# A change to a kernel

A Trainium2 kernel in raw Bass. Each change is traced through the code before it is run; then its result is given, and at the end why.

## The inputs

From the reference program:

~~~python
D_MODEL = 1024
BATCH = 1
SEQ = 256
DEPTH = 1
HEAD_DIM = 64
N_DIFF_HEADS = D_MODEL // 2 // (2 * HEAD_DIM)
DIFF_WIDTH = N_DIFF_HEADS * 2 * HEAD_DIM
N_DIL_HEADS = D_MODEL // 2 // HEAD_DIM
DIL_WIDTH = N_DIL_HEADS * HEAD_DIM
MIX_WIDTH = DIFF_WIDTH + DIL_WIDTH
DIL_PATTERNS = ((128, 1), (512, 4), (2048, 16))
N_BUCKETS = 32
REL_MAX_DIST = 1024
Q_BLOCK = 128
N_EXPERTS = 16
EC_K = 2
D_FF = 256 * ((8 * D_MODEL // 3 + 255) // 256)
NORM_EPS = 1e-6
SUBLN_EPS = 1e-5
NEG = -1e30
DEPTH_2 = 2
GRID_W = 64
CTX_LEN = 256
N_MIXERS = 3
ROPE_THETA = 10000.0
LN_EPS = 1e-5
RMS_EPS = 1e-6
D_FF_2 = 4 * D_MODEL
MLA_HEADS = 8
MLA_Q_RANK = 512
MLA_KV_RANK = 256
MLA_NOPE = 128
MLA_ROPE = 64
MLA_V = 128
NA_HEADS = 16
NA_HEAD_DIM = D_MODEL // NA_HEADS
NA_WIN_ROWS = 8
NA_WIN_COLS = 16
GQA_HEAD_DIM = 128
GQA_Q_HEADS = D_MODEL // GQA_HEAD_DIM
GQA_KV_HEADS = GQA_Q_HEADS // 4
GQA_GROUP = GQA_Q_HEADS // GQA_KV_HEADS
_drawn_inputs = setup_inputs
def setup_inputs(seed=0):
    out = dict(first_inputs(seed))
    for name, value in second_inputs(seed + 1).items():
        if name != "x":
            out[name + "_2"] = value
    return out
def setup_inputs(seed=0):
    import zlib
    import numpy as np
    out = dict(_drawn_inputs(seed))
    spreads = {}
    factors = {'lam_q1': 3.134,
     'lam_q2': 8.0,
     'subln_g': 4.225,
     'norm2_g': 3.586,
     'norm_f_g': 2.85,
     'mla_q_norm_2': 8.0,
     'mla_kv_norm_2': 8.0,
     'na_b_qkv_2': 8.0,
     'na_rpb_2': 8.0}
    for name, (base, spread) in spreads.items():
        noise = np.random.default_rng([zlib.crc32(name.encode()), seed]).standard_normal(out[name].shape)
        drawn = base * np.exp(spread * noise) if base else spread * noise
        out[name] = __import__('jax').numpy.asarray(drawn.astype(out[name].dtype))
    for name, factor in factors.items():
        out[name] = (out[name] * factor).astype(out[name].dtype)
    return out
~~~

## The kernel

This version passes the check below. Parts that the changes do not touch are left out, as marked.

~~~python
from contextlib import ExitStack
import numpy as np
import concourse.bass as bass
from concourse import mybir
F32 = mybir.dt.float32
ALU = mybir.AluOpType
ACT = mybir.ActivationFunctionType
AX = mybir.AxisListType
P = 128
D = 1024
KC = D // P
S = 256
NT = S // P
HD = 64
DIFF_HEADS, DIL_HEADS = 4, 8
HALF_W = D // 2
N_IN = 3 * D
# ... lines 18 to 22 left out
MLA_HEADS, Q_RANK, KV_RANK, NOPE, ROPE = 8, 512, 256, 128, 64
NA_HEADS, NA_ROWS, NA_COLS, GRID_W = 16, 8, 16, 64
RPB_W = 2 * NA_COLS - 1
# ... lines 26 to 30 left out
REL = 2 * S - 1
WIN = 3 * P
ADA_W = N_IN // 8
NA_WIN = 5 * RPB_W + GRID_W
C_ID, C_FLIP, C_MASK, C_ROPE, C_IOTA, C_ALL = 0, 128, 256, 512, 768, 800
V_ADA, V_N1, V_N2, V_C, V_SUB, V_QN, V_KVN, V_BQKV, V_ALL = 0, 96, 104, 112, 128, 129, 133, 135, 159
def shape_constants():
# ... lines 38 to 55 left out
    hot = np.zeros((32, 512), np.float32)
    hot[bucket, np.arange(REL)] = 1.0
# ... lines 58 to 61 left out
class Steps:
    def __init__(self, sem, names):
        self.sem, self.names, self.done = sem, list(names), 0
    def __call__(self, name):
        assert self.names[self.done] == name, (self.names[self.done], name)
        self.done += 1
        return 1
    def at(self, name):
        return self.names.index(name) + 1
class Count:
    def __init__(self, sem):
        self.sem, self.n = sem, 0
# ... lines 74 to 76 left out
class Job:
    def __init__(self, mms, evac, on, last_of=()):
        self.mms, self.evac, self.on, self.last_of = mms, evac, on, last_of
def build(nc, A):
    ctx = ExitStack()
    with nc.Block(no_gpsimd_drain=True) as block, ctx:
        def sem(name):
            return ctx.enter_context(nc.semaphore(name))
        def sb(name, shape, on=None):
            return (on or ctx).enter_context(nc.sbuf_tensor(name, [P] + list(shape), F32))
        ps = ctx.enter_context(nc.psum_tensor("ps", [P, 8, 512], F32))
        ring = sb("ring", [SLOTS, SLOT])
        cst = sb("cst", [C_ALL])
        vcol = sb("vcol", [160])
        x = sb("x", [NT, D])
        modc = sb("modc", [2, 48, 2])
        small = sb("small", [64])
        zeros = sb("zeros", [P])
# ... lines 95 to 99 left out
        scp = sb("scp", [KC, 32])
        ident = cst[:, C_ID:C_ID + P]
        flip = cst[:, C_FLIP:C_FLIP + P]
        slot_loaded = [sem(f"slot{i}_loaded") for i in range(SLOTS)]
        job_done = Count(sem("job_done"))
        job_act = Count(sem("job_act_evac"))
        job_dve = Count(sem("job_dve_evac"))
# ... lines 107 to 118 left out
        released = {}
# ... lines 120 to 128 left out
        class Loop:
            def __init__(self, srcs, turns):
                assert len(srcs) % SLOTS == 0
                self.srcs, self.turns, self.n0, self.used = srcs, turns, len(pieces), {}
                for i in range(len(srcs) * turns):
                    if i < SLOTS:
                        plan(*srcs[i](0))
                    else:
                        loads[len(pieces) % SLOTS] += 1
                        arrival[len(pieces)] = 16 * loads[len(pieces) % SLOTS]
                        pieces.append(None)
            def arrived(self, pe, m, i):
                pe.wait_ge(slot_loaded[(self.n0 + i) % SLOTS], m * (16 * len(self.srcs) // SLOTS) + arrival[self.n0 + i])
                return self.n0 + i
            def uses(self, i, s, value, per_turn):
                self.used[i] = (s, value, per_turn)
            def end(self):
                n = len(self.srcs)
                for i in range(n - SLOTS, n):
                    s, value, per = self.used[i]
                    released[self.n0 + n * (self.turns - 1) + i] = (s, value + (self.turns - 1) * per)
            def feed(self, sp):
                assert fed[0] == self.n0 + SLOTS, (fed[0], self.n0)
                n = len(self.srcs)
                def load(m, i, after, turn):
                    s, value, per = self.used[after]
                    src, cols = self.srcs[i](m)
                    dst = slot(self.n0 + i, cols)
                    if len(src.shape) == 3:
                        dst = dst.rearrange("p (k f) -> p k f", k=src.shape[1])
                    sp.wait_ge(s, turn * per + value)
                    sp.dma_start(dst, src).then_inc(slot_loaded[(self.n0 + i) % SLOTS], 16)
                with sp.Fori(0, self.turns - 1) as m:
                    for i in range(SLOTS, n):
                        load(m, i, i - SLOTS, m)
                    for i in range(SLOTS):
                        load(m + 1, i, n - SLOTS + i, m)
                for i in range(SLOTS, n):
                    load(self.turns - 1, i, i - SLOTS, self.turns - 1)
                fed[0] = self.n0 + n * self.turns
        def slot(n, cols):
            return ring[:, n % SLOTS, 0:cols]
        def feed(sp, limit=None):
            while fed[0] < len(pieces) and (limit is None or fed[0] < limit):
                n = fed[0]
                if pieces[n] is None or (n >= SLOTS and n - SLOTS not in released):
                    return
                if n >= SLOTS:
                    sp.wait_ge(*released[n - SLOTS])
                src, cols = pieces[n]
                dst = slot(n, cols)
                if len(src.shape) == 3:
                    dst = dst.rearrange("p (k f) -> p k f", k=src.shape[1])
                sp.dma_start(dst, src).then_inc(slot_loaded[n % SLOTS], 16)
                fed[0] += 1
        def arrived(pe, n):
            pe.wait_ge(slot_loaded[n % SLOTS], arrival[n])
        class Run:
            def __init__(self, jobs, banks=(0, 1, 2, 3)):
                self.jobs, self.banks = jobs, banks
                self.base = job_done.take(len(jobs))
                self.pos, self.count = [], {"act": 0, "dve": 0}
                self.first = {"act": job_act.take(sum(j.on == "act" for j in jobs)),
                              "dve": job_dve.take(sum(j.on == "dve" for j in jobs))}
                for j in jobs:
                    self.count[j.on] += 1
                    self.pos.append(self.count[j.on])
            def out_of(self, eng, i):
                j = self.jobs[i]
                s = job_act if j.on == "act" else job_dve
                eng.wait_ge(s.sem, self.first[j.on] + self.pos[i])
            def finished(self, eng):
                for on, s in (("act", job_act), ("dve", job_dve)):
                    if self.count[on]:
                        eng.wait_ge(s.sem, self.first[on] + self.count[on])
            def pe(self, pe):
                seen = set()
                for i, j in enumerate(self.jobs):
                    if i >= len(self.banks):
                        self.out_of(pe, i - len(self.banks))
                    bank = ps[:, self.banks[i % len(self.banks)], :]
                    for (rows, lo, hi), lhsT, rhs, start, stop, tr, piece in j.mms:
                        if piece is not None and piece not in seen:
                            arrived(pe, piece)
                            seen.add(piece)
                        if tr:
                            last = nc.tensor.transpose(bank[0:rows, lo:hi], lhsT, rhs)
                        else:
                            last = nc.tensor.matmul(bank[0:rows, lo:hi], lhsT, rhs, start=start, stop=stop)
                    last.then_inc(job_done.sem, 1)
                    for piece in j.last_of:
                        released[piece] = (job_done.sem, self.base + i + 1)
            def ev(self, eng, on):
                for i, j in enumerate(self.jobs):
                    if j.on == on:
# ... lines 224 to 229 stand in the diff
        def to_dve(out, scale=None, bias=None, cols=None):
            def go(bank):
                b = bank if cols is None else bank[:, 0:cols]
                if scale is None and bias is None:
                    return nc.vector.tensor_copy(out, b)
                if bias is None:
                    return nc.vector.tensor_scalar(out, b, scale, None, ALU.mult)
                if scale is None:
                    return nc.vector.tensor_scalar(out, b, bias, None, ALU.add)
                return nc.vector.tensor_scalar(out, b, scale, bias, ALU.mult, ALU.add)
            return go
        def turn(i, out, scale=None, bias=None, cols=None):
            if i % 2 == 0:
                return to_act(out, 1.0 if scale is None else scale, 0.0 if bias is None else bias, cols), "act"
            return to_dve(out, scale, bias, cols), "dve"
        def transposes(n, src, dst, scale=None, bias=None):
            jobs = []
            for c in range(n):
                mms = [((P, t * P, t * P + P), src(t, c), ident, True, True, True, None) for t in range(NT)]
                ev, on = turn(c, dst(c), scale and scale(c), bias and bias(c), S)
                jobs.append(Job(mms, ev, on))
            return jobs
        def vc(i):
            return vcol[:, i:i + 1]
        class Attention:
            def __init__(self, name, units, probs, probsT, fill=None, bank=0):
                self.units, self.probs, self.probsT, self.fill = units, probs, probsT, fill
                self.bank = bank
                n = len(units)
                self.b = {k: c.take(n) for k, c in (("s", score_done), ("m", max_done), ("e", exp_done),
                                                    ("t", probT_done), ("ts", probT_sb), ("pv", pv_done),
                                                    ("o", out_done))}
                self.scaled = 0
            def finished(self, eng):
                eng.wait_ge(out_done.sem, self.b["o"] + len(self.units))
            def pe(self, pe):
                for _ in self.pe_units(pe):
                    pass
            def pe_units(self, pe):
                def scores(u):
                    if u >= 2:
                        pe.wait_ge(exp_done.sem, self.b["e"] + u - 1)
                    for lo, hi, lhsT, rhs, start, stop in self.units[u]["scores"]:
                        last = nc.tensor.matmul(ps[:, self.bank + u % 2, lo:hi], lhsT, rhs, start=start, stop=stop,
                                                skip_group_check=True)
                    last.then_inc(score_done.sem, 1)
                def turn_over(u):
# ... lines 277 to 280 left out
                    for t in range(nt):
                        for c in range(nk):
                            col = (c * nt + t) * P
                            last = nc.tensor.transpose(ps[:, self.bank + 2, col:col + P],
                                                       self.probs[:, u % 2, (t * nk + c) * P:(t * nk + c + 1) * P], ident)
                    last.then_inc(probT_done.sem, 1)
                def times_values(u):
# ... lines 288 to 291 left out
                    for t in range(nt):
                        for c in range(nk):
# ... lines 294 to 296 left out
                            last = nc.tensor.matmul(ps[:, self.bank + 3, o:o + v.shape[1]], self.probsT[:, u % 2, col:col + P],
# ... lines 298 to 310 left out
            def act(self, act):
                for u, unit in enumerate(self.units):
# ... lines 313 to 318 left out
                    for t in range(unit["nt"]):
                        last = nc.scalar.activation(self.probs[:, u % 2, t * w:t * w + w], ps[:, self.bank + u % 2, t * w:t * w + w],
                                                    ACT.Exp, bias=small[:, 2 * (u % 4) + t:2 * (u % 4) + t + 1],
                                                    accum_out=small[:, 8 + 2 * (u % 4) + t:9 + 2 * (u % 4) + t])
                    last.then_inc(exp_done.sem, 1)
            def dve(self, dve, own, tally):
# ... lines 325 to 332 left out
                def results(u):
# ... lines 334 to 336 left out
                    for t in range(unit["nt"]):
                        out = unit["out"](t)
                        o = 256 * (u % 2) + t * P
                        part = ps[:, self.bank + 3, o:o + out.shape[1]]
# ... lines 341 to 347 left out
                for u, unit in enumerate(self.units):
# ... lines 349 to 354 left out
                    nc.vector.tensor_copy(self.probsT[:, u % 2, :], ps[:, self.bank + 2, :]).then_inc(probT_sb.sem, 1)
# ... lines 356 to 378 left out
        def rms_names(n):
            return [f"sq{i}" for i in range(n)] + ["sd"]
        def rms_act(act, acts, dves, srcs, junk, at):
            for i, src in enumerate(srcs):
                nc.scalar.activation(junk[:, 0:src.shape[1]], src, ACT.Square,
                                     accum_out=small[:, at + i:at + i + 1]).then_inc(acts.sem, acts(f"sq{i}"))
                act.wait_ge(acts.sem, acts.at(f"sq{i}"))
            act.wait_ge(dves.sem, dves.at("var"))
            nc.scalar.activation(small[:, at:at + len(srcs)], small[:, at:at + len(srcs)], ACT.Sqrt)\
              .then_inc(acts.sem, acts("sd"))
        def rms_dve(dve, acts, dves, groups, at):
            n = sum(g[0] for g in groups)
            dve.wait_ge(acts.sem, acts.at(f"sq{n - 1}"))
# ... lines 392 to 396 left out
            last.then_inc(dves.sem, dves("var"))
            dve.wait_ge(acts.sem, acts.at("sd"))
            link(dve, nc.vector.reciprocal(small[:, at:at + n], small[:, at:at + n]))
        def ln_dve(dve, acts, dves, y, gain, shift, stats, which=""):
# ... lines 401 to 404 left out
            var = stats[:, :, 13:14]
            nc.vector.tensor_scalar(small[:, 40:42], var.rearrange("p t o -> p (t o)"), 1e-5, None, ALU.add)\
# ... lines 407 to 417 left out
        def ln_act(act, acts, dves, which=""):
            act.wait_ge(dves.sem, dves.at("ln_var" + which))
            nc.scalar.activation(small[:, 42:44], small[:, 40:42], ACT.Sqrt).then_inc(acts.sem, acts("ln_sd" + which))
        ada_w = A["ada_w_2"]
        ada_ids = [[], []]
        def plan_ada(layer, lo, hi):
            for i in range(lo, hi):
                half, k = divmod(i, KC)
                ada_ids[layer].append(plan(ada_w[layer, k * P:(k + 1) * P, half * N_IN:(half + 1) * N_IN], N_IN))
        def ada_piece(pe, layer, i, base, bank0):
            n = ada_ids[layer][i]
            k = i % KC
            arrived(pe, n)
            for b in range(8):
                j = b % 4
                last = nc.tensor.matmul(ps[32 * j:32 * j + 32, bank0 + b // 4, 0:ADA_W], scp[:, k, :],
                                        slot(n, N_IN)[:, ADA_W * b:ADA_W * b + ADA_W], start=(k == 0), stop=(k == KC - 1))
            last.then_inc(ada_done.sem, 1)
            released[n] = (ada_done.sem, base + i + 1)
        def ada_jobs(layer, half, rows):
            jobs = []
            for b in range(2):
                chunk = 24 * half + 12 * b
                mms = [((P, P * c, P * c + P), rows[:, b, P * c:P * c + P], ident, True, True, True, None) for c in range(3)]
                def ev(bank, chunk=chunk):
                    src = bank[:, 0:ADA_W].rearrange("p (c j s) -> p j c s", c=3, j=4)[:, :, :, 0:2]
                    dst = modc[:, layer, chunk:chunk + 12, :].rearrange("p (j c) s -> p j c s", c=3)
                    add = vcol[:, V_ADA + 48 * layer + chunk:V_ADA + 48 * layer + chunk + 12]\
                        .rearrange("p (j c o) -> p j c o", c=3, o=1).to_broadcast([P, 4, 3, 2])
                    return nc.vector.tensor_tensor(dst, src, add, ALU.add)
                jobs.append(Job(mms, ev, "dve"))
            return jobs
        def mod(layer, which, c, stream):
            return modc[:, layer, which * KC + c, stream:stream + 1]
        w_in = A["w_in"]
        id_in = [plan(w_in[0, k * P:(k + 1) * P, :], N_IN) for k in range(KC)]
        plan_ada(0, 0, 2 * KC)
        w_out = A["w_out"].rearrange("l (k p) f -> l p k f", p=P)
        def plan_square(w):
            where = {}
            for lo, hi in ((0, 3), (3, 6), (6, 8)):
                n = plan(w[:, lo:hi, :], (hi - lo) * D)
                for k in range(lo, hi):
                    where[k] = (n, k - lo)
            return where
        id_out = plan_square(w_out[0])
# ... lines 464 to 471 stand in the diff
        table_dram = nc.dram_tensor("bias_table", [12, 512], F32).ap()
        first = ExitStack()
        h = sb("h", [NT, D], first)
        hT = sb("hT", [KC, S], first)
        early = ExitStack()
        qkT = sb("qkT", [16, S], early)
        vv = sb("vv", [NT, D], early)
        window = sb("window", [12, WIN], early)
        probs = sb("probs", [2, 512], early)
        probsT = sb("probsT", [2, 512], early)
        vrow = sb("vrow", [2, P], early)
        hot = sb("hot", [512], early)
        rel_b = sb("rel_b", [12], early)
# ... lines 485 to 503 stand in the diff
            for n in range(16):
# ... lines 505 to 538 stand in the diff
            sp.dma_start(window[:, :, :], src).then_inc(win_loaded, 16)
# ... lines 540 to 547 stand in the diff
                    ("mla_kv_norm_2", V_KVN, 2), ("na_b_qkv_2", V_BQKV, 24)]
            for name, at, n in rows:
# ... lines 550 to 581 stand in the diff
            dve.wait_ge(a1.sem, a1.at("silu"))
            link(dve, nc.vector.tensor_scalar(small[:, 44:60], small[:, 44:60], 1.0, None, ALU.add))
            link(dve, nc.vector.reciprocal(small[:, 44:60], small[:, 44:60]))
            dve.wait_ge(v1.sem, v1.at("cols"))
            nc.vector.tensor_tensor(scp[:, :, 0:2], vcol[:, V_C:V_C + 16].rearrange("p (s k) -> p k s", s=2),
                                    small[:, 44:60].rearrange("p (s k) -> p k s", s=2), ALU.mult)\
              .then_inc(v1.sem, v1("scp"))
# ... lines 589 to 596 stand in the diff
            for t in range(NT):
                sc.append((t * S, t * S + S, qkT[lo:lo + HD, q, t * P:(t + 1) * P], qkT[lo:lo + HD, k, :], True, False))
                off = P * (1 - t)
                sc.append((t * S, t * S + S, flip, window[:, table, off:off + S], False, True))
            return {"nt": NT, "scores": sc, "v": v, "out": out, "minus": minus}
        mix = h
        units = []
        for hh in range(DIFF_HEADS):
            for s in range(2):
                units.append(unit1(hh, 4 + hh, s, hh, lambda c, hh=hh: vv[:, c, P * hh:P * hh + P],
                                   lambda t, hh=hh: mix[:, t, P * hh:P * hh + P],
                                   small[:, 25:26] if s else None))
        for hh in range(DIL_HEADS):
            units.append(unit1(8 + hh // 2, 12 + hh // 2, hh, DIFF_HEADS + hh,
                               lambda c, hh=hh: vv[:, c, 512 + HD * hh:512 + HD * hh + HD],
                               lambda t, hh=hh: mix[:, t, 512 + HD * hh:512 + HD * hh + HD]))
        ada_base = ada_done.take(16)
        att1 = Attention("a1", units, probs, probsT, fill=lambda pe, u: ada_piece(pe, 0, u, ada_base, 4 + 2 * (u // KC)))
        @block.tensor
# ... lines 616 to 621 stand in the diff
            feed(sp)
        @block.scalar
        def _(act):
            att1.act(act)
        @block.vector
        def _(dve):
            att1.dve(dve, dve_own, dve_count)
        early.close()
        gate_d = A["w_gate"].rearrange("l e k f -> (l e k) f")
        up_d = A["w_up"].rearrange("l e k f -> (l e k) f")
        down_d = A["w_down"].rearrange("l e k f -> (l e k) f")
        PIECES = 24
        def moe_piece(e, i):
            if i < 2 * KC:
                src = (gate_d, up_d)[i % 2]
                return src[bass.ds(e * D + (i // 2) * P, P), :], D_FF
            c = 3 * (i - 2 * KC)
            n = min(3, FCH - c)
            rows = down_d[bass.ds(e * D_FF, D_FF), :].rearrange("(p c) f -> p c f", p=P)
            return rows[:, c:c + n, :], n * D
        def mla_sources():
            dq = A["mla_w_dq_2"].rearrange("l (k p) f -> p (l k) f", p=P)
            uq = A["mla_w_uq_2"].rearrange("l (k p) f -> p (l k) f", p=P)
            return {"dq": [(dq[:, 4 * i:4 * i + 4, :], 4 * Q_RANK) for i in range(2)],
                    "dkv": [(A["mla_w_dkv_2"].rearrange("l (k p) f -> p (l k) f", p=P), KC * (KV_RANK + ROPE))],
                    "uq": [(uq[:, 2 * i:2 * i + 2, :], 2 * MLA_HEADS * (NOPE + ROPE)) for i in range(2)],
                    "ukv": [(A["mla_w_ukv_2"][0, k * P:(k + 1) * P, :], 2 * D) for k in range(2)]}
        def plan_mla(ids, *names):
            for name in names:
                if name == "o":
                    ids["o"] = plan_square(A["mla_w_o_2"].rearrange("l (k p) f -> p (l k) f", p=P))
                else:
                    ids[name] = [plan(*src) for src in mla_sources()[name]]
        GROUPS = D_FF2 // (2 * P)
        def mlp_piece(layer, w, g):
            if w == 1:
                return A["mlp_w1_2"][layer].rearrange("(k p) f -> p k f", p=P)[:, :, bass.ds(g * (2 * P), 2 * P)], KC * 2 * P
            return A["mlp_w2_2"][layer, bass.ds(g * (2 * P), 2 * P), :].rearrange("(k p) f -> p k f", p=P), 2 * D
# ... lines 660 to 670 left out
        for d in range(2):
            for i in range(PIECES):
                pair_at[d, i] = len(pair_srcs)
                pair_srcs.append(lambda m, d=d, i=i: moe_piece(m * 2 + (LEAD + d), i))
                if i in MLP_AFTER:
                    w, g = MLP_AFTER[i]
                    pair_at[d, "mlp", i] = len(pair_srcs)
                    pair_srcs.append(lambda m, w=w, g=2 * d + g: mlp_piece(0, w, m * 4 + g))
# ... lines 679 to 690 left out
        TURN = 4
# ... lines 692 to 704 left out
        sq = view(kTc, 4, 512)[:, 0:2, :]
# ... lines 706 to 714 left out
        junk = view(kTc, 2, D)[:, 1, :]
        scol = sb("scol", [8], mid)
        a2 = Steps(sem("p2_act"), ["row0", "row2", "subsd"] + rms_names(NT) + ["ra"])
        v2 = Steps(sem("p2_dve"), ["row1", "row3", "subvar", "sub", "var", "h", "lmax", "aff", "slot", "sel"])
        def row_out(row, bank, eng):
            src = ps[:, bank, 0:ADA_W]
# ... lines 721 to 724 left out
        def out_jobs():
            jobs = []
            for t in range(NT):
                for half in range(2):
                    mms = [((P, 0, 512), hT[:, k, t * P:(t + 1) * P], sq_at(id_out, k, 512 * half, 512 * half + 512),
                            k == 0, k == KC - 1, False, id_out[k][0]) for k in range(KC)]
                    part = x[:, t, 512 * half:512 * half + 512]
# ... lines 732 to 746 left out
        def gather_jobs():
            jobs = []
            for c in range(KC):
                mms = [((P, 0, 512), h[:, t, c * P:(c + 1) * P], sel[:, t, :, :].rearrange("p e s -> p (e s)"),
# ... lines 751 to 753 left out
            for e in range(0, N_EXPERTS, 2):
                mms = [((P, 256 * d + t * P, 256 * d + t * P + P), selg[:, t, e + d, :, :].rearrange("p j s -> p (j s)"),
# ... lines 756 to 786 left out
        def _(act):
# ... lines 788 to 791 left out
            nc.scalar.activation(small[:, 32:40], small[:, 24:32], ACT.Sqrt).then_inc(a2.sem, a2("subsd"))
# ... lines 793 to 797 left out
            for t in range(NT):
                last = nc.scalar.activation(aff[:, t, :], lg[:, t, :], ACT.Exp, bias=small[:, 50 + t:51 + t],
                                            accum_out=small[:, 52 + t:53 + t])
# ... lines 801 to 803 left out
        def _(dve):
# ... lines 805 to 823 left out
            for i in (1, 4):
                part = modc[:, 0, 8 * i:8 * i + 8, :]
# ... lines 826 to 844 left out
            src = affT
            for r in range(CAP // 8):
                dst = work if r % 2 == 0 else maskT
                link(dve, nc.vector.max(top8[0:16, :], src[0:16, :]))
                link(dve, nc.vector.match_replace(dst[0:16, :], top8[0:16, :], src[0:16, :], -1.0))
                src = dst
# ... lines 851 to 870 left out
        def modulated(layer, which, s, dst, off=0):
# ... lines 872 to 874 left out
        def gate_jobs(layer, which, s, gB):
            jobs = []
            for half in range(2):
                mms = [((P, c * P, c * P + P), mod(layer, which, 4 * half + c, s).to_broadcast([P, P]), ident,
# ... lines 879 to 890 left out
        def square_jobs(oT, where, s, gB):
            jobs = []
            for t in range(NT):
                for half in range(2):
                    mms = [((P, 0, 512), oT[:, k, t * P:(t + 1) * P], sq_at(where, k, 512 * half, 512 * half + 512),
                            k == 0, k == KC - 1, False, where[k][0]) for k in range(KC)]
                    part = streams[s][:, t, 512 * half:512 * half + 512]
# ... lines 898 to 901 left out
        class LatentAttention:
            def __init__(self, s, ids, buf, banks):
# ... lines 904 to 910 left out
                for t in range(NT):
                    mms = [((P, 0, Q_RANK), hT[:, k, t * P:(t + 1) * P],
# ... lines 913 to 917 left out
                for t in range(NT):
                    mms = [((P, 0, w), hT[:, k, t * P:(t + 1) * P], slot(ids["dkv"][0], KC * w)[:, k * w:(k + 1) * w],
# ... lines 920 to 934 left out
                for t in range(NT):
                    mms = [((P, 0, 512), cqT[:, k, t * P:(t + 1) * P], uq(k, 0, 0), k == 0, k == 3, False,
# ... lines 937 to 939 left out
                for hh in range(MLA_HEADS):
                    mms = [((P, 0, S), uq(k, hh * (NOPE + ROPE), NOPE), cqT[:, k, :], k == 0, k == 3, False,
# ... lines 942 to 946 left out
                for hh in range(MLA_HEADS):
                    mms = [((P, 0, S), slot(ids["ukv"][k], 2 * D)[:, 256 * hh:256 * hh + P], ckvT[:, k, :], k == 0, k == 1,
# ... lines 949 to 951 left out
                for t in range(NT):
                    for half in range(2):
                        def wv(k, half=half):
                            return slot(ids["ukv"][k], 2 * D).rearrange("p (h f) -> p h f", f=256)[:, 4 * half:4 * half + 4, P:256]
                        mms = [((P, 0, 512), ckvT[:, k, t * P:(t + 1) * P], wv(k), k == 0, k == 1, False, ids["ukv"][k])
# ... lines 957 to 961 left out
                self.a = Steps(sem(f"{name}_act"), rms_names(4))
                self.v = Steps(sem(f"{name}_dve"), ["var", "norms"] + ["rope_q"] * (s == 0))
# ... lines 964 to 1010 left out
            def dve_down(self, dve):
# ... lines 1012 to 1016 left out
                for t in range(NT):
# ... lines 1018 to 1022 left out
                    src = ckv[:, t, KV_RANK:].rearrange("p (o f) -> p o f", o=1).to_broadcast([P, 2, ROPE])
# ... lines 1024 to 1080 left out
        ca = Steps(sem("ctx_act"), ["ln_sd", "ln_sd2"])
        cv = Steps(sem("ctx_dve"), ["ln_var", "ln_done", "ln_var2", "ln_done2"])
# ... lines 1083 to 1087 left out
        def expert_pe(pe, e, piece, used, between):
# ... lines 1089 to 1104 left out
            for i in range(6):
                at = ps[:, 3, P * i:P * i + P] if i < 4 else ps[:, 0, P * (i - 4):P * (i - 4) + P]
                src = hg[:, i:512:4] if i < 4 else hg[:, 508 + i:768:2]
# ... lines 1108 to 1134 left out
        def expert_act(act, e):
            act.wait_ge(moe_used, e * PIECES + 2 * KC)
            nc.scalar.activation(eg[:, 0:512], ps[:, 0, :], ACT.Exp, scale=-1.0)
            nc.scalar.activation(eg[:, 512:768], ps[:, 2, 0:256], ACT.Exp, scale=-1.0).then_inc(e_exp, 1)
            act.wait_ge(e_tr, e + 1)
            nc.scalar.activation(hgT[:, 0:512], ps[:, 3, :], ACT.Identity).then_inc(e_trA, 1)
            act.wait_ge(moe_used, e * PIECES + PIECES)
            nc.scalar.activation(ye[:, 0:512], ps[:, 1, :], ACT.Identity).then_inc(e_yA, 1)
        def expert_dve(dve, e):
# ... lines 1144 to 1148 left out
            nc.vector.tensor_tensor(eg[:, 0:512], ps[:, 0, :], eg[:, 0:512], ALU.mult).then_inc(e_own, 1)
            nc.vector.tensor_tensor(eg[:, 512:768], ps[:, 2, 0:256], eg[:, 512:768], ALU.mult).then_inc(e_own, 1)
            dve.wait_ge(e_own, e * 4 + 4)
            nc.vector.tensor_tensor(hg[:, 0:512], ps[:, 1, :], eg[:, 0:512], ALU.mult)
            nc.vector.tensor_tensor(hg[:, 512:768], ps[:, 2, 256:512], eg[:, 512:768], ALU.mult).then_inc(e_h, 1)
            dve.wait_ge(e_tr, e + 1)
            nc.vector.tensor_copy(hgT[:, 512:768], ps[:, 0, 0:256]).then_inc(e_trV, 1)
            dve.wait_ge(moe_used, e * PIECES + PIECES)
            nc.vector.tensor_copy(ye[:, 512:1024], ps[:, 2, :]).then_inc(e_yV, 1)
# ... lines 1158 to 1163 left out
        def _(pe):
# ... lines 1165 to 1206 left out
            def straight(e):
                def piece(i):
                    arrived(pe, moe_ids[e, i])
                    return slot(moe_ids[e, i], SLOT)
                def used(i):
# ... lines 1212 to 1215 left out
            with pe.Fori(0, PAIRS) as m:
                for d in range(2):
                    def piece(i):
# ... lines 1219 to 1271 left out
        def _(act):
            nc.scalar.activation(small[:, 63:64], zeros[:, 0:1], ACT.Identity).then_inc(e_sc, 1)
# ... lines 1274 to 1290 left out
            with act.Fori(0, PAIRS) as m:
                for d in range(2):
                    for g in range(2):
                        act.wait_ge(c_used, m * 8 + (4 * d + 2 * g + 1))
                        nc.scalar.activation(m_relu[:, g, :], ps[:, 3, :], ACT.Relu).then_inc(c_relu, 1)
# ... lines 1296 to 1347 left out
        af, vf = Steps(sem("pf_act"), rms_names(NT)), Steps(sem("pf_dve"), ["var", "x"])
        @block.scalar
        def _(act):
            act.wait_ge(e_add, N_EXPERTS + 1)
            act.dma_start(lnb[:, 0, :], A["norm_f_g"].partition_broadcast(P)).then_inc(ln_loaded.sem, 16)
# ... lines 1353 to 1365 left out
        def mixer_end(name, layer, s, att, o, oT, where, before=None, beside=None):
# ... lines 1367 to 1371 left out
            a, v = Steps(sem(f"{name}_act"), ["pre", "ln_sd"]), Steps(sem(f"{name}_dve"), ["ln_var", "ln_done"])
# ... lines 1373 to 1415 left out
            def normed(eng):
                eng.wait_ge(v.sem, v.at("ln_done"))
            return banks_free, normed
        def mlp(name, layer, s, loop, banks_free, input_normed, prefetch=None, beside=None):
# ... lines 1420 to 1427 left out
            a, v = Steps(sem(f"{name}_act"), ["ln_sd"]), Steps(sem(f"{name}_dve"), ["ln_var", "ln_done"])
# ... lines 1429 to 1433 left out
            def _(pe):
# ... lines 1435 to 1444 left out
                with pe.Fori(0, turns) as m:
                    for i, (w, g) in enumerate(ORDER):
# ... lines 1447 to 1465 left out
                        loop.uses(i, mlp_used.sem, used + i + 1, 8)
# ... lines 1467 to 1475 left out
            def _(act):
# ... lines 1477 to 1482 left out
                with act.Fori(0, turns) as m:
                    for g in range(TURN):
                        act.wait_ge(mlp_used.sem, m * 8 + (used + pos[1, g]))
                        nc.scalar.activation(relu[:, g % 2, :], ps[:, g % 2, :], ACT.Relu).then_inc(relu_done.sem, 1)
                ln_act(act, a, v)
            @block.vector
            def _(dve):
# ... lines 1490 to 1497 left out
                dve.wait_ge(mlp_used.sem, used + 8 * turns)
# ... lines 1499 to 1508 left out
            def normed(eng):
                eng.wait_ge(v.sem, v.at("ln_done"))
# ... lines 1511 to 1556 left out
            def __init__(self):
                self.rows = ada_rows
                self.rows_out = sem("ada_rows_out")
# ... lines 1560 to 1581 left out
        def load_window(act):
            rpb = A["na_rpb_2"]
            for par in range(2):
                src = bass.AP(tensor=rpb.tensor, offset=rpb.offset + 4 * RPB_W + 15 + 31 * par - 63,
                              ap=[[1, 64], [RPB_N, NA_HEADS], [1, NA_WIN]])
                act.dma_start(naw[64 * par:64 * par + 64, :, :], src).then_inc(window_loaded, 16)
# ... lines 1588 to 1597 left out
        jobs = []
# ... lines 1599 to 1601 left out
            def ev(bank, n=n):
                return nc.vector.tensor_scalar(qT[:, n, :], bank[:, 0:S], vc(V_BQKV + n), HD ** -0.5, ALU.add, ALU.mult)
# ... lines 1604 to 1614 left out
                def ev(bank, t=t, half=half):
                    return nc.vector.tensor_tensor(va(t)[:, 512 * half:512 * half + 512], bank,
                                                   vb[:, 512 * half:512 * half + 512], ALU.add)
# ... lines 1618 to 1677 left out
        def _(sp):
            normed(sp)
            sp.dma_start(A["out"].rearrange("b (t p) d -> p (b t) d", p=P), x[:, :, :]).then_inc(stored, 16)
# ... lines 1681 to 1702 left out
~~~

## The check

Each version is built for the chip and then run in the instruction-level simulator with its race detector on. The run must end, and the outputs must be finite and agree with the reference within bounds. A version can fail by a data race, a semaphore race, a deadlock, NaN or inf, wrong values, a read of memory that it has not written, or a refusal by the build. The simulator fills memory that was never written with NaN and refuses most reads of bytes that still belong to an earlier tile.

## Change 1, to the kernel above

~~~diff
--- before.py
+++ after.py
@@ -224,6 +224,37 @@
                         eng.wait_ge(job_done.sem, self.base + i + 1)
                         s = job_act if on == "act" else job_dve
                         j.evac(ps[:, self.banks[i % len(self.banks)], :]).then_inc(s.sem, 1)
+        class Pass(Run):
+            def __init__(self, jobs, banks, per, used=None):
+                super().__init__(jobs, banks)
+                self.per, self.used = per, used
+            def part(self, i):
+                w = 512 // self.per
+                return ps[:, self.banks[i // self.per], w * (i % self.per):w * (i % self.per) + w]
+            def pe(self, pe, free=None):
+                depth = len(self.jobs[0].mms)
+                for k in range(depth):
+                    for i, j in enumerate(self.jobs):
+                        if k == 0 and free is not None:
+                            free(pe, i)
+                        _, lhsT, rhs, _, _, _, piece = j.mms[k]
+                        if i == 0:
+                            arrived(pe, piece)
+                        last = nc.tensor.matmul(self.part(i), lhsT, rhs, start=(k == 0 and i % self.per == 0),
+                                                stop=(k == depth - 1), skip_group_check=True)
+                        if k == depth - 1:
+                            last.then_inc(job_done.sem, 1)
+                    if self.used is not None:
+                        if k < depth - 1:
+                            last.then_inc(self.used, 1)
+                            released[piece] = (self.used, k + 1)
+                        else:
+                            released[piece] = (job_done.sem, self.base + len(self.jobs))
+            def ev(self, eng, on):
+                for i, j in enumerate(self.jobs):
+                    if j.on == on:
+                        eng.wait_ge(job_done.sem, self.base + i + 1)
+                        j.evac(self.part(i)).then_inc((job_act if on == "act" else job_dve).sem, 1)
         def to_act(out, scale=1.0, bias=0.0, cols=None):
             return lambda bank: nc.scalar.activation(out, bank if cols is None else bank[:, 0:cols],
                                                      ACT.Identity, bias=bias, scale=scale)
@@ -464,8 +495,11 @@
         def sq_at(where, k, lo, hi):
             n, r = where[k]
             return slot(n, SLOT)[:, r * D + lo:r * D + hi]
-        small_loaded = sem("small_loaded")
-        x_loaded = sem("x_loaded")
+        rows_loaded = sem("rows_loaded")
+        table_loaded = sem("bias_parts_loaded")
+        lam_loaded = sem("lambda_loaded")
+        x_loaded = [sem(f"x{t}_loaded") for t in range(NT)]
+        w_in_used = sem("w_in_used")
         cx_loaded = sem("ctx_loaded")
         wr_loaded = sem("w_router_loaded")
         w_r = sb("w_r", [KC, N_EXPERTS])
@@ -485,19 +519,20 @@
         plog = sb("plog", [512], early)
         lamv = sb("lamv", [4, HD], early)
         junk = view(probs, 1, D)[:, 0, :]
-        a1 = Steps(sem("p1_act"), ["silu"] + rms_names(NT) + ["lam"])
-        v1 = Steps(sem("p1_dve"), ["cols", "var", "h0", "h1", "lamsum", "scp"])
+        a1 = Steps(sem("p1_act"), rms_names(NT) + ["silu", "lam"])
+        v1 = Steps(sem("p1_dve"), ["zeros", "cols", "var", "h0", "h1", "lamsum", "scp"])
         t1 = sem("p1_table_stored")
         win_loaded = sem("window_loaded")
-        vjobs = [Job([((P, 0, P), vrow[:, 0, :], ident, True, True, True, None)], to_dve(vcol[:, 0:P], cols=P), "dve"),
+        cjobs = [Job([((P, 0, P), vrow[:, 0, :], ident, True, True, True, None)], to_dve(vcol[:, 0:P], cols=P), "dve"),
                  Job([((P, 0, V_ALL - P), vrow[0:V_ALL - P, 1, :], ident[0:V_ALL - P, 0:V_ALL - P], True, True, True, None)],
-                     to_dve(vcol[:, P:V_ALL], cols=V_ALL - P), "dve"),
-                 Job([((12, 0, REL), rel_b[0:32, :], hot[0:32, 0:REL], True, True, False, None)],
+                     to_dve(vcol[:, P:V_ALL], cols=V_ALL - P), "dve")]
+        tjobs = [Job([((12, 0, REL), rel_b[0:32, :], hot[0:32, 0:REL], True, True, False, None)],
                      lambda bank: nc.vector.tensor_tensor(plog[0:12, 0:REL], bank[0:12, 0:REL], plog[0:12, 0:REL], ALU.add),
                      "dve")]
-        run_v = Run(vjobs)
+        run_v = Run(cjobs)
         run_h = Run(transposes(KC, lambda t, c: h[:, t, c * P:(c + 1) * P], lambda c: hT[:, c, :],
                                scale=lambda c: vc(V_N1 + c)))
+        run_b = Run(tjobs, (4,))
         def projections():
             jobs = []
             cols = [0, 512, 1536, 2048]
@@ -505,34 +540,44 @@
                 lo = cols[n // 4] + (n % 4) * P
                 mms = [((P, 0, S), slot(id_in[k], N_IN)[:, lo:lo + P], hT[:, k, :], k == 0, k == KC - 1, False, id_in[k])
                        for k in range(KC)]
-                ev, on = turn(n, qkT[:, n, :], HD ** -0.5 if n // 4 in (0, 2) else None, None, S)
+                ev, on = turn(n, qkT[:, n, :], HD ** -0.5 if n // 4 in (0, 2) else None)
                 jobs.append(Job(mms, ev, on))
+            return jobs
+        def value_jobs():
+            jobs = []
             for n, lo in enumerate((1024, 2560)):
                 for t in range(NT):
                     mms = [((P, 0, 512), hT[:, k, t * P:(t + 1) * P], slot(id_in[k], N_IN)[:, lo:lo + 512],
                             k == 0, k == KC - 1, False, id_in[k]) for k in range(KC)]
                     ev, on = turn(t, vv[:, t, 512 * n:512 * n + 512])
-                    jobs.append(Job(mms, ev, on, id_in if (n, t) == (1, 1) else ()))
+                    jobs.append(Job(mms, ev, on))
             return jobs
-        run_p = Run(projections(), (0, 1, 2, 3, 4, 5, 6, 7))
+        run_p = Pass(projections(), (0, 1, 2, 3, 4, 5, 6, 7), 2)
+        run_pv = Pass(value_jobs(), (0, 1, 2, 3), 1, w_in_used)
         x_dram = A["x"].rearrange("b (t p) d -> p (b t) d", p=P)
         @block.tensor
         def _(pe):
-            pe.wait_ge(small_loaded, 16 * 17)
+            pe.wait_ge(rows_loaded, 16 * 10)
             run_v.pe(pe)
             run_v.finished(pe)
             pe.wait_ge(v1.sem, v1.at("h1"))
             run_h.pe(pe)
+            pe.wait_ge(table_loaded, 16 * 3)
+            run_b.pe(pe)
             run_h.finished(pe)
+            run_b.finished(pe)
             run_p.pe(pe)
+            def free(pe, i):
+                run_p.out_of(pe, 2 * i)
+                run_p.out_of(pe, 2 * i + 1)
+            run_pv.pe(pe, free)
         @block.sync
         def _(sp):
-            sp.dma_start(x[:, :, :], x_dram).then_inc(x_loaded, 16)
-            feed(sp, 2)
-            sp.wait_ge(small_loaded, 16 * 17)
+            for t in range(NT):
+                sp.dma_start(x[:, t, :], x_dram[:, t, :]).then_inc(x_loaded[t], 16)
             feed(sp, SLOTS)
             sp.dma_start(cx[:, :, :], A["ctx_2"].rearrange("b (t p) d -> p (b t) d", p=P)).then_inc(cx_loaded, 16)
-            run_v.finished(sp)
+            run_b.finished(sp)
             sp.dma_start(table_dram, plog[0:12, :]).then_inc(t1, 16)
             sp.wait_ge(t1, 16)
             src = bass.AP(tensor=table_dram.tensor, offset=table_dram.offset, ap=[[1, P], [512, 12], [1, WIN]])
@@ -540,8 +585,8 @@
             feed(sp)
         @block.scalar
         def _(act):
-            def load(dst, src):
-                act.dma_start(dst, src).then_inc(small_loaded, 16)
+            def load(dst, src, landed=rows_loaded):
+                act.dma_start(dst, src).then_inc(landed, 16)
             load(cst[:, :], A["cst"])
             rows = [("ada_b_2", V_ADA, 96), ("norm1_g", V_N1, 8), ("norm2_g", V_N2, 8), ("c_2", V_C, 8),
                     ("c_ctx_2", V_C + 8, 8), ("subln_g", V_SUB, 1), ("mla_q_norm_2", V_QN, 4),
@@ -550,32 +595,44 @@
                 a = A[name]
                 a = a.rearrange("(n f) -> n f", f=P) if len(a.shape) == 1 else a.rearrange("l (n f) -> (l n) f", f=P)
                 load(vrow[at % P:at % P + n, at // P, :], a)
-            load(hot[0:32, :], A["bucket_hot"])
+            load(hot[0:32, :], A["bucket_hot"], table_loaded)
+            load(plog[0:12, :], A["pattern_log"], table_loaded)
+            load(rel_b[0:32, :], A["rel_bias"], table_loaded)
+            act.wait_ge(v1.sem, v1.at("zeros"))
+            nc.scalar.activation(small[:, 62:63], zeros[:, 0:1], ACT.Sqrt)
+            for t in range(NT):
+                act.wait_ge(x_loaded[t], 16)
+                if t:
+                    act.wait_ge(a1.sem, a1.at(f"sq{t - 1}"))
+                nc.scalar.activation(junk, x[:, t, :], ACT.Square, accum_out=small[:, t:t + 1])\
+                  .then_inc(a1.sem, a1(f"sq{t}"))
+            act.wait_ge(v1.sem, v1.at("var"))
+            nc.scalar.activation(small[:, 0:NT], small[:, 0:NT], ACT.Sqrt).then_inc(a1.sem, a1("sd"))
+            for i, name in enumerate(("lam_q1", "lam_k1", "lam_q2", "lam_k2")):
+                load(lamv[:, i, :], A[name].partition_broadcast(P), lam_loaded)
             act.dma_start(w_r[:, :, :], A["w_router"].rearrange("l (k p) e -> p (l k) e", p=P)).then_inc(wr_loaded, 16)
-            load(plog[0:12, :], A["pattern_log"])
-            load(rel_b[0:32, :], A["rel_bias"])
-            for i, name in enumerate(("lam_q1", "lam_k1", "lam_q2", "lam_k2")):
-                load(lamv[:, i, :], A[name].partition_broadcast(P))
-            act.wait_ge(x_loaded, 16)
+            run_h.ev(act, "act")
             act.wait_ge(v1.sem, v1.at("cols"))
             nc.scalar.activation(small[:, 44:60], vcol[:, V_C:V_C + 16], ACT.Exp, scale=-1.0)\
               .then_inc(a1.sem, a1("silu"))
-            rms_act(act, a1, v1, [x[:, t, :] for t in range(NT)], junk, 0)
             act.wait_ge(v1.sem, v1.at("lamsum"))
             nc.scalar.activation(small[:, 4:6], small[:, 4:6], ACT.Exp).then_inc(a1.sem, a1("lam"))
-            run_h.ev(act, "act")
             run_p.ev(act, "act")
+            run_pv.ev(act, "act")
         @block.vector
         def _(dve):
+            nc.vector.memset(zeros[:, :], 0.0).then_inc(v1.sem, v1("zeros"))
+            nc.vector.memset(scp[:, :, :], 0.0)
             run_v.ev(dve, "dve")
             run_v.finished(dve)
-            nc.vector.memset(zeros[:, :], 0.0)
-            nc.vector.memset(scp[:, :, :], 0.0).then_inc(v1.sem, v1("cols"))
-            dve.wait_ge(x_loaded, 16)
+            nc.vector.memset(small[:, 61:62], 0.0).then_inc(v1.sem, v1("cols"))
             rms_dve(dve, a1, v1, [(NT, D, 1e-6)], 0)
             for t in range(NT):
                 nc.vector.tensor_scalar(h[:, t, :], x[:, t, :], small[:, t:t + 1], None, ALU.mult)\
                   .then_inc(v1.sem, v1(f"h{t}"))
+            run_h.ev(dve, "dve")
+            run_b.ev(dve, "dve")
+            dve.wait_ge(lam_loaded, 16 * 4)
             lam4 = lamv[:, :, :].rearrange("p (a b) d -> p a b d", a=2)
             link(dve, nc.vector.tensor_tensor(lam4[:, :, 0, :], lam4[:, :, 0, :], lam4[:, :, 1, :], ALU.mult))
             nc.vector.reduce_sum(small[:, 4:6], lam4[:, :, 0, :], AX.X).then_inc(v1.sem, v1("lamsum"))
@@ -589,8 +646,8 @@
             dve.wait_ge(a1.sem, a1.at("lam"))
             link(dve, nc.vector.tensor_tensor(small[:, 24:25], small[:, 5:6], small[:, 4:5], ALU.subtract))
             link(dve, nc.vector.tensor_scalar(small[:, 25:26], small[:, 24:25], -0.2, None, ALU.add))
-            run_h.ev(dve, "dve")
             run_p.ev(dve, "dve")
+            run_pv.ev(dve, "dve")
         def unit1(q, k, hh, table, v, out, minus=None):
             lo = HD * (hh % 2)
             sc = []
@@ -616,6 +673,7 @@
         def _(pe):
             pe.wait_ge(win_loaded, 16)
             run_p.finished(pe)
+            run_pv.finished(pe)
             att1.pe(pe)
         @block.sync
         def _(sp):
~~~

### Trace

1. The hunks, in order.
 - New class `Pass(Run)`: K-outer matmuls, `per` jobs in each bank, optional per-piece release.
 - `small_loaded` becomes `rows_loaded`, `table_loaded` and `lam_loaded`; `x_loaded` becomes a list of two; `w_in_used` is new.
 - The `a1` step list is reordered, and `v1` gains a first step "zeros". `vjobs` splits into `cjobs` (banks 0, 1) and `tjobs` (bank 4). `run_p` becomes a two-per-bank Pass over banks 0-7, and `run_pv` a one-per-bank Pass over banks 0-3.
 - The tensor and sync blocks get new waits, and x is loaded per tile.
 - In the scalar block the loads are reordered and the square/sqrt statistics move ahead of the "silu" step.
 - In the vector block the memsets come first, then a dummy memset of `small[:, 61:62]`, with `run_h.ev` earlier and the new `run_b.ev` after it.
 - The attention block adds `run_pv.finished(pe)`.

2. DMA counts. `rows_loaded` receives `cst` plus nine entries of `rows` (ada, norm1, norm2, c, c_ctx, subln, q_norm, kv_norm, b_qkv), so 10 loads and 160, matching `16 * 10`. `table_loaded` receives hot, plog and rel_b: 48, matching `16 * 3`. `lam_loaded` receives four: 64. The old total of 17 agrees with 10+3+4. Every wait is for the full total, so no intermediate count can satisfy one early. Each x tile has its own semaphore.

3. Step order. `Steps.__call__` asserts order. `a1` is sq0, sq1, sd, silu, lam; the scalar block emits squares, sqrt, then after `run_h.ev` "silu", then "lam". `v1` is zeros, cols, var, h0, h1, lamsum, scp; the vector block emits them in that order. No assertion fires, and each semaphore has one incrementing engine.

4. Is anything read before it is written? The Sqrt preload reads `zeros[:, 0:1]` after `v1.at("zeros")`. The squares wait on `x_loaded[t]`; sq1 waits for sq0 before rewriting `junk`. The vector engine reads x after `rms_dve` waits for the last square, which itself followed both x waits. `run_h.ev(act)` reads `vc(V_N1 + c)`: the scalar engine has waited for "var", which comes after `run_v.finished(dve)`, so vcol has landed. `run_b.ev` reads plog; the tensor engine waited for `table_loaded` before the matmul whose `job_done` the vector engine awaits. The lam sum waits for `lam_loaded`. All close.

5. Does the scp memset still precede its partial overwrite? It now carries no increment. The later `small[:, 61:62]` memset posts "cols", and the vector block executes `dve.wait_ge(v1.sem, v1.at("cols"))` before writing `scp[:, :, 0:2]`. The Trainium skill calls the vector queue strict FIFO, and the evacuation wait in `run_v.finished(dve)` also lies between. Columns 61 and 62 do not meet 44:60 or 63:64 in the printed lines.

6. Semaphore bases. Constructors run in the order run_v, run_h, run_b, run_p, run_pv. Relative to run_v's base, `job_done` ranges are 1-2, 3-10, 11, 12-27, 28-31. The tensor engine issues in exactly that order. `job_dve` takes 2, 4, 1, 8, 2, and the vector block evacuates in that order. `job_act` takes 4, 8, 2 for run_h, run_p, run_pv, in that order on the scalar engine. No wait is met by another run's count.

7. Deadlock. The scalar engine issues rows and table loads before any wait. Its "var" wait needs run_v and the squares, both available. Run_h needs "h1", then both engines drain it. The vector engine next does run_b, then lamsum; it waits for silu, which the scalar engine posts before waiting for lamsum. Then the scp chain, then lam and the lambda chain, then run_p. The sync queue waits for `run_b.finished`, which needs no piece past the first ring fill. No cycle appears.

8. Pass arithmetic for run_p, `per` = 2: job 0 writes bank 0 columns 0-255, job 1 bank 0 columns 256-511, job 15 bank 7 columns 256-511. At k=0, job 0 has start true and job 1 start false. The Trainium skill on PSUM says a first matmul clears bits over the whole bank for the written quadrants, and a clear bit means overwrite. Job 1 therefore overwrites at k=0, both add at k=1..7, and no later start clears partial sums. Shapes: `part(i)` is [P, 256], and `qkT[:, n, :]` is 256 wide. For run_pv the width is 512 and every job starts its own bank.

9. Bank reuse. The tensor engine waits for `run_h.finished` and `run_b.finished` before run_p, so banks 0-4 are drained and hT is complete. Before run_pv's job i enters bank i, `free` waits for run_p jobs 2i and 2i+1, precisely the two occupants of that bank. For i=3 these are jobs 6 and 7. Before attention, both runs must be finished, which covers banks 0-7.

10. Ring release. Run_p leaves `used` as None and releases nothing; run_pv reads each w_in piece last. For k=0 the fourth matmul raises `w_in_used` to 1 and `released[piece]` is (w_in_used, 1); k=6 gives 7; k=7 uses `job_done` at base+4. Matmuls complete in program order, so earlier reads of that slot by run_p are over. The sync block's feed is traced after the tensor block, so the dict entries exist. SLOTS is in left-out lines, but the former jobs held all eight pieces until the last, so eight already fit.

11. Same-bank access by several engines. Job 0 is evacuated by scalar after its k=7 matmul, while job 1's k=7 matmul may still write the other half of bank 0; vector then reads job 1 perhaps beside scalar. The Trainium skill on PSUM says that hardware raises a collision for different engines on one bank and quadrant, disjoint columns included. Nothing orders job 0's scalar read against job 1's write or against the vector read. Byte ranges are disjoint: 0-255 against 256-511. Whether the checker judges by bytes or banks is the open point. The kernel that passes splits attention bank +3 in halves by `256 * (u % 2)`, a layout useful mainly when a unit is written while the previous one is read; the waits that would settle it are left out.

12. Other uses. Old names `small_loaded` and scalar `x_loaded` have no printed use remaining. Four more semaphores is a small growth, and no new SBUF buffer is added.

13. Weighing. Counts, step orders, accumulation bits, bank reuse and slot release all close. The remaining danger is the two-per-bank evacuation in step 11, where bytes never overlap but a bank-granular checker would object with a PSUM conflict. The riskiest data access, job 1's non-start overwrite, closes on `start=(k == 0 and i % self.per == 0)`. A pass is the forecast, with a bank conflict as the main alternative.

Verdict before the run: it passes the check (chance of passing: 60 in 100).

### Result

The version failed with a data race.

~~~text
PsumBankConflict: PSUM bank conflict (core 0): Activation READ(ps) and the earlier PE WRITE(ps) both use PSUM bank 0, partitions 0-31, and nothing orders them: the earlier instruction is PE instruction #133 and engine Activation is only synchronized with PE instructions through #132.
Prior Instruction I-203 :  PE Matmult out=[dt.float32@ps_set+256:[[4096, 128], [1, 256]]] in=[dt.float32@hT_set+1792:[[2048, 128], [1, 256]], dt.float32@ring_set+21632:[[24576, 128], [1, 128]]] start_tensor_calc=False stop_tensor_calc=True tile_size=(128, 128) tile_position=(0, 0)  update:S[job_done]++1
Current Instruction I-341 : ACT Activation wait:S[job_done]>=12 out=[dt.float32@qkT_set:[[4096, 128], [1, 256]]] in=[dt.float32@ps_set:[[4096, 128], [1, 256]], 0, 0.125, 0] func=ActivationFunctionType.Identity  update:S[job_act_evac]++1
~~~

## Trying a fix

Step 11 found it: PE #133 is job 1's last matmul (`ps_set+256`), while I-341 waits only for 12, job 0's count. A repair must hold both reads until the bank's last matmul and give both jobs of a bank to one engine, because step 11's scalar-vector pair stays unordered otherwise.

~~~diff
--- before.py
+++ after.py
@@ -254,5 +254,5 @@
                 for i, j in enumerate(self.jobs):
                     if j.on == on:
-                        eng.wait_ge(job_done.sem, self.base + i + 1)
+                        eng.wait_ge(job_done.sem, self.base + (i // self.per + 1) * self.per)
                         j.evac(self.part(i)).then_inc((job_act if on == "act" else job_dve).sem, 1)
         def to_act(out, scale=1.0, bias=0.0, cols=None):
@@ -541,5 +541,5 @@
                 mms = [((P, 0, S), slot(id_in[k], N_IN)[:, lo:lo + P], hT[:, k, :], k == 0, k == KC - 1, False, id_in[k])
                        for k in range(KC)]
-                ev, on = turn(n, qkT[:, n, :], HD ** -0.5 if n // 4 in (0, 2) else None)
+                ev, on = turn(n // 2, qkT[:, n, :], HD ** -0.5 if n // 4 in (0, 2) else None)
                 jobs.append(Job(mms, ev, on))
             return jobs
~~~

Jobs 0 and 1 now wait for 13 and both go to scalar; jobs 2 and 3 wait for 15 and go to vector, and so on. `free` still awaits both occupants before `run_pv` writes. Each engine keeps eight jobs, so bases hold, and `per` 1 leaves `run_pv` unchanged. The awaited matmuls need no evacuation, so no deadlock arises. The remaining risk is a second fault later in the reordered start, hidden by this early stop. Chance of passing: 86 in 100.

The patched version passed the check.

The run confirms that the two hunks together satisfy the check; neither was tested alone, and the patched version was not run on a chip. The patch cures the fault: each read waits for its bank's last matmul, and one engine reads both halves. It gives up evacuating job 0 while job 1's last matmul runs. The two-per-bank layout stays, and `run_pv`, with `per` = 1, keeps its waits and engines. The words "A repair must hold both reads" were too strict: job 1's last matmul could instead wait for job 0's read, and a wait between the two reads would let two engines share the bank. The message reported only the read against the write; that the two reads by different engines were unordered follows from the printed waits and was not shown by a run.

## Why change 1 failed

The deciding rule is in the message and in the Trainium skill on PSUM: accesses by two engines must be ordered by bank and 32-partition quadrant, not by columns. Before the change every projection job had a whole bank, and `out_of` guarded its reuse, so waiting for the job's own matmul was enough. A chip would be harmed too if the accesses overlap: the skill reports status 1004 and wrong data for colliding readers.

The trace in hindsight. Step 11 found the exact pair, job 0's scalar read and job 1's write, and said "Nothing orders job 0's scalar read against job 1's write or against the vector read". It then left the finding open with "Whether the checker judges by bytes or banks is the open point", and step 13 forecast a pass. The check counts races, and the rule cited in that same step includes disjoint columns, so the bank decides. The appeal to attention's `256 * (u % 2)` layout was a guess: a split of a bank does not show that two engines may use its halves together.

Step 6 already gave the base from which both jobs' counts follow. Step 9 checked only entry of a new run into a bank, not the sharing within one `Pass`. Step 8, on the accumulation bits, and step 9, on bank reuse, hold. The patched version has neither the write-read nor the read-read conflict.

To carry over. When a change packs several accumulation jobs into one PSUM bank, check that each evacuation is ordered, before or after, against every matmul that writes the same bank and 32-partition quadrant, and that two engines do not evacuate them unordered, even at disjoint columns. When nothing holds the later matmuls back, as here, the evacuation has to wait for the last of them.
